# A change to a kernel

A Trainium2 kernel in raw Bass. Each change is traced through the code before it is run; then its result is given, and at the end why.

## The inputs

From the reference program:

~~~python
D_MODEL = 1024
BATCH = 1
SEQ = 1024
DEPTH = 1
N_META = 16
EPS = 1e-6
POOL_WINDOWS = (2, 4, 8, 16)
N_POOL_GROUPS = 4
D_POOL = D_MODEL // 2
POOL_GROUP = D_POOL // N_POOL_GROUPS
N_HEADS = 8
D_LAT = D_MODEL // 8
N_IDX_HEADS = 8
D_IDX = 32
INDEX_SCALE = (N_IDX_HEADS ** -0.5) * (D_IDX ** -0.5)
ATTN_SCALE = D_LAT ** -0.5
Q_BLOCK = 128
TOP_K_MAX = 256
D_CONV = D_MODEL // 2
CONV_WIDTH = 3
N_BRANCH = 3
D_FF = -(-8 * D_MODEL // (3 * 256)) * 256
SPLITS = (D_POOL, N_HEADS * D_LAT, D_LAT, N_IDX_HEADS * D_IDX, D_IDX,
          N_IDX_HEADS, D_CONV, D_CONV, D_CONV, N_BRANCH * D_MODEL)
N_IN = sum(SPLITS)
MEM_LEN = 256
HEAD_DIM = 64
CHUNK = 128
A_GROUPS = 4
A_WIDTH = D_MODEL // 2
A_GROUP_W = A_WIDTH // A_GROUPS
SWA_HEADS = 4
SWA_KV_HEADS = 2
SWA_WIDTH = SWA_HEADS * HEAD_DIM
SWA_KV_WIDTH = SWA_KV_HEADS * HEAD_DIM
WINDOW = 128
MEM_HEADS = 4
MEM_WIDTH = MEM_HEADS * HEAD_DIM
MIX_WIDTH = A_WIDTH + SWA_WIDTH + MEM_WIDTH
N_BUCKETS = 32
NEG = -1e30
def setup_inputs(seed=0):
    out = dict(first_inputs(seed))
    for name, value in second_inputs(seed + 1).items():
        if name != "x":
            out[name + "_2"] = value
    return out
def setup_inputs(seed=0):
    import zlib
    import numpy as np
    out = dict(_drawn_inputs(seed))
    spreads = {}
    factors = {'b_gate': 8.0,
     'kv_norm_g': 3.459,
     'mem_norm_g_2': 8.0,
     'v_norm_g_2': 17.576,
     'v_norm_b_2': 41.808,
     'attn_sinks_2': 129.772,
     'b_spatial_2': 5.51,
     'rel_bias_2': 28.044}
    for name, (base, spread) in spreads.items():
        noise = np.random.default_rng([zlib.crc32(name.encode()), seed]).standard_normal(out[name].shape)
        drawn = base * np.exp(spread * noise) if base else spread * noise
        out[name] = __import__('jax').numpy.asarray(drawn.astype(out[name].dtype))
    for name, factor in factors.items():
        out[name] = (out[name] * factor).astype(out[name].dtype)
    return out
~~~

## The kernel

This version passes the check below. Parts that the changes do not touch are left out, as marked.

~~~python
from contextlib import ExitStack
import numpy as np
import concourse.bass as bass
from concourse import mybir
ALU = mybir.AluOpType
ACT = mybir.ActivationFunctionType
F32 = mybir.dt.float32
F32R = mybir.dt.float32r
P = 128
D = 1024
KD = D // P
S = 1024
META = 16
T = S + META
# ... lines 15 to 20 left out
FC = D_FF // P
BANK = 512
NB = S // P
MEM = 256
DH = 64
# ... lines 26 to 31 left out
HALF = [(0, BANK), (BANK, BANK)]
# ... lines 33 to 47 left out
        tiles.extend((key, j) for j in range(n_tiles))
# ... lines 49 to 84 left out
        ticks.extend((key, j) for j in range(n))
# ... lines 86 to 120 left out
def build(nc, I, out, scratch):
# ... lines 122 to 129 left out
    AT2 = {key: PB2 + n for n, key in enumerate(PANELS2)}
    TICK2 = {key: L2 + n for n, key in enumerate(TICKS2)}
# ... lines 132 to 145 left out
        kind, m = key
        if kind == "wout":
            return I["w_out_2"][0][P * m:P * m + P, :]
        if kind in ("mk", "mv"):
# ... lines 150 to 155 left out
        kind, m = key
        cols = {"c": C0, "kw": KI0, "qi": QI0 + P * m, "u": U0 + P * m, "q": Q0 + P * m, "cb": CB0 + P * m,
                "cc": CC0 + P * m, "cu": CU0 + P * m, "g0": G0 + P * m, "g1": G0 + D + P * m, "g2": G0 + 2 * D + P * m}
        if kind in cols:
# ... lines 160 to 165 left out
    with ExitStack() as ctx:
# ... lines 167 to 174 left out
        x_hi = place("x_hi", [P, KD, T], F32R)
        x_lo = place("x_lo", [P, KD, T], F32R)
        W_RAW = at[0]
        w_raw = place("w_raw", [P, 2, KD * P], F32)
        w_hi = place("w_hi", [P, 2, KD * P], F32R)
        w_lo = place("w_lo", [P, 2, KD * P], F32R)
# ... lines 181 to 212 left out
        mx2 = place("mx2", [P, 2, 4], F32)
# ... lines 214 to 218 left out
        ST = at[0]
# ... lines 220 to 278 left out
        def xb(low, prod, k):
# ... lines 280 to 282 left out
            return (x_lo if low else x_hi)[:, m + k, t0:t0 + BANK]
# ... lines 284 to 298 left out
        def sr(low, s):
            k = s % SLOTS
            if s >= 5 * HJ - 1:
                return (x_lo if low else x_hi)[:, k, BANK:S]
            return x_hi[:, k, 0:BANK] if not low else x_lo[:, k, 0:BANK] if k < 4 else x_hi[:, k + 2, 0:BANK]
# ... lines 304 to 309 left out
        RS = 1152 + 2 * KD * T * 4 + 6 * KD * P * 4
# ... lines 311 to 344 left out
        bias = place("bias", [P, 4, 2 * P], F32, ST + 8 * S)
# ... lines 346 to 351 left out
        p_s = place("p_s", [P, 2, 4, 2 * P], F32, ST + 12 * S)
        p2_hi = place("p2_hi", [P, 2, BANK], F32R, ST + 20 * S)
        p2_lo = place("p2_lo", [P, 2, BANK], F32R, ST + 24 * S)
        z_s = place("z_s", [P, BANK], F32, RS + 32 * S)
# ... lines 356 to 359 left out
        ps = ctx.enter_context(nc.psum_tensor("ps", [P, 8, BANK], F32))
# ... lines 361 to 364 left out
        whi_done, wlo_done, lin_full, pair_full = sem("whi_done"), sem("wlo_done"), sem("lin_full"), sem("pair_full")
# ... lines 366 to 376 left out
        gate_done, y_done, gated, gate_used = sem("gate_done"), sem("y_done"), sem("gated"), sem("gate_used")
# ... lines 378 to 395 left out
        zt_done, b_done = sem("zt_done"), sem("b_done")
        mx_step, pn_step, pt_full = sem("mx_step"), sem("pn_step"), sem("pt_full")
# ... lines 398 to 405 left out
        SCORES = [(b, k0 + ch * w, w, hg) for b in range(NB) for k0, nch, w in pieces(b) for ch in range(nch) for hg in range(2)]
# ... lines 407 to 415 left out
        GROUPS = [(b, g) for b in range(NB) for g in range(2)]
# ... lines 417 to 459 left out
        zs_done, ZS_0 = gate_done, 4 * KD
        zcopy_done, ZCOPY_0 = y_done, 4 * KD
        e2_done, E2_0 = exp_done, 4 * len(GROUPS)
# ... lines 463 to 496 left out
        def released2(key, j):
            kind, m = key
            if kind == "z":
                return (zs_done, ZS_0 + 2 * (m - 4) + j + 1) if m >= 4 else (zcopy_done, ZCOPY_0 + 4 * m + j + 1)
# ... lines 501 to 507 left out
        LIN_AT = {key: n for n, key in enumerate(LINEAR2)}
        def lin_bank(key, j):
            kind, m = key
            return {"mk": 1 + m, "mv": 4 + m}.get(kind, LIN_AT[key, j] % 3)
        def up_released(key):
            kind, n = key
            return {"x2": (x2_copied, X2_0 + n + 1), "mem": (memlo_done, MEMLO_0 + 2 * n + 2), "wsp": (wtlo_done, WTLO_0 + 1),
# ... lines 515 to 520 stand in the diff
        def released(key, j):
            kind, m = key
            if kind in ("g0", "g2"):
                return gate_done, 2 * (m + (KD if kind == "g2" else 0)) + j + 1
            if kind in ("wa", "wc"):
                return y_done, 2 * (m + (KD if kind == "wc" else 0)) + j + 1
# ... lines 527 to 603 left out
        MX = 3 * NB
        def out_weights(k):
            if k < 2:
                p = AT2["wout", k]
                return w_hi[:, p % 2, :], w_lo[:, p % 2, :]
# ... lines 609 to 611 left out
        def _(sp):
# ... lines 613 to 617 left out
            def load(p, src):
                if p >= 2:
                    sp.wait_ge(wlo_done, p - 1)
                dst = w_raw[:, p % 2, 0:width(p)]
                sp.dma_start(dst.rearrange("p (k c) -> p k c", c=P) if len(src.shape) == 3 else dst, src).then_inc(raw_load[p % 2], 16)
# ... lines 623 to 708 left out
            def store_inner(j):
# ... lines 710 to 712 left out
                for k, src in enumerate((a[0], a_cmb[1], a_cmb[0], b[0], a_cmb[3], a_cmb[2], b[1])):
                    sp.dma_start(as_scratch[k, j], src[:, :]).then_inc(as_store[j % 2], 16)
            for n in range(FC):
# ... lines 716 to 731 left out
                else:
                    sp.wait_ge(wdt_done, WDT_DONE_0 + 4 * j + 4)
                    for k, src in enumerate((wt1[:, :], wdr[:, 0, :], wdr[:, 1, :], wdr[:, 2, :])):
                        sp.dma_start(wt_scratch[k, j], src).then_inc(wt_store, 16)
# ... lines 736 to 739 left out
            for s in range(STEPS):
# ... lines 741 to 761 left out
                if s in PANEL_STEPS:
                    key = PANELS2[PANEL_STEPS.index(s)]
                    load(AT2[key], second_source(key))
# ... lines 765 to 780 left out
            for key in PANELS2[6:]:
                load(AT2[key], second_source(key))
                if key == ("sq", 0):
                    sp.wait_ge(skf_done, SKF_0 + 4)
                    sp.dma_start(kd_f[DH:P, 0, :], kd_f[0:DH, 0, :]).then_inc(kd_copies, 16)
                    sp.dma_start(kd_f[0:DH, 1, :], kd_f[DH:P, 1, :]).then_inc(kd_copies, 16)
                if key == ("wout", 2):
                    for n in range(4):
                        sp.wait_ge(x2_store[n], 32)
                    sp.wait_ge(lg_full, LG_0 + len(UNITS2))
                    sp.dma_start(x2_tok[:, :, :], x2_scratch.rearrange("(r p) d -> p r d", p=P)).then_inc(x2_load, 16)
                    sp.wait_ge(pt_full, len(TURN_AT))
                    sp.dma_start(pg[:, :], I["post_norm_g_2"][0].partition_broadcast(P)).then_inc(pg_load, 16)
                    sp.wait_ge(pv_full, PV_0 + len(UNITS2))
# ... lines 795 to 802 left out
        def _(pe):
# ... lines 804 to 809 left out
            def product(key, rhs_hi, rhs_lo, chunks, kd=KD, extra=None, ready=None, behind=None):
                p = PANEL_AT[key]
                s = p % 2
                pe.wait_ge(wlo_done, p + 1)
                for j, (t0, n) in enumerate(chunks):
# ... lines 815 to 825 left out
                    mm.then_inc(lin_full, 1)
# ... lines 827 to 861 left out
            def first_tile(kind, j, group, between=None):
                p = PANEL_AT[kind, 0]
                pe.wait_ge(wlo_done, p + 1)
                pe.wait_ge(xlo_done, KD * group + KD)
                b, (t0, n) = open_tile(TILE_AT[(kind, 0), j]), FULL[j]
                for k in range(KD):
# ... lines 868 to 870 left out
                    if k == KD - 1:
                        mm.then_inc(lin_full, 1)
# ... lines 873 to 884 left out
            for j, (t0, w) in enumerate(FULL):
                b = open_tile(TILE_AT[("csum", 0), j])
                pe.wait_ge(csq_done, j + 1)
                pe.matmul(ps[:, b, 0:w], ones[:, :], c_sq[:, t0:t0 + w], start=True, stop=True).then_inc(lin_full, 1)
# ... lines 889 to 892 left out
            mm.then_inc(lin_full, 1)
            def scores(n):
                blk, k0, w, hg = SCORES[n]
# ... lines 896 to 910 left out
            for m in range(4):
                scored_product("u", m, FULL)
                if m == 2:
                    pe.wait_ge(cn_done, 1)
                    for j, (t0, tiles, _) in enumerate(XGROUPS):
# ... lines 916 to 918 left out
                        mm.then_inc(lin_full, 1)
# ... lines 920 to 922 left out
            pe.wait_ge(wlo_done, p + 1)
            for g in range(4):
                pe.wait_ge(pooled_done, g + 1)
                for j, (t0, w) in enumerate(HALF):
# ... lines 927 to 929 left out
                    mm.then_inc(lin_full, 1)
# ... lines 931 to 958 left out
            def dense(i, parts=(0, 1)):
                key, j = BEHIND[i]
                p, n = PANEL_AT[key], TILE_AT[key, j]
                if 0 in parts:
                    pe.wait_ge(wlo_done, p + 1)
# ... lines 964 to 976 left out
                for k in [k for part in parts for k in range(4 * part, 4 * part + 4)]:
                    for e, (w, r) in enumerate(((w_hi, x_hi), (w_hi, x_lo), (w_lo, x_hi))):
                        mm = pe.matmul(ps[:, tile_bank(key, j), :], w[:, p % 2, P * k:P * k + P], r[:, k, t0:t0 + BANK],
                                       start=k == 0 and e == 0, stop=k == KD - 1 and e == 2)
                if 1 in parts:
                    mm.then_inc(lin_full, 1)
# ... lines 983 to 995 left out
            def weigh(g, r):
# ... lines 997 to 1002 left out
                elif r == 0 and g >= 1:
# ... lines 1004 to 1030 left out
            for m in range(KD):
                product(("wb1", m), x_hi, x_lo, [(BANK, BANK)])
# ... lines 1033 to 1037 left out
            def norm_spread(h):
                pe.wait_ge(diag_done, 4 * h + 4)
                pe.matmul(ps[:, 6 - h, :], ones[:, :], n_diag[:, HALF[h][0]:HALF[h][0] + BANK], start=True, stop=True).then_inc(rs_full, 1)
            for h in range(2):
                for m in range(KD):
                    product(("wo%d" % h, m), x_hi, x_lo, [HALF[h]], ready=KD * h if m == 0 else None)
# ... lines 1044 to 1123 left out
            def final_norm_spread(h, b):
                pe.wait_ge(diag_done, 8 + 4 * h + 4)
                pe.matmul(ps[:, b, :], ones[:, :], n_diag[:, HALF[h][0]:HALF[h][0] + BANK], start=True, stop=True).then_inc(rs_full, 1)
            def linear(key, j, rhs_hi, rhs_lo, t0, n, inside=None):
                p = AT2[key]
                at = LIN_AT[key, j]
                pe.wait_ge(wlo_done, p + 1)
                if at >= 3:
                    pe.wait_ge(*released2(*LINEAR2[at - 3]))
                for k in range(KD):
                    if key == ("au", 0):
                        pe.wait_ge(nlo_odd if k % 2 else nlo_even, 4 * j + k // 2 + 1)
                    for i, (wt, r) in enumerate(((w_hi, rhs_hi), (w_hi, rhs_lo), (w_lo, rhs_hi))):
                        mm = pe.matmul(ps[:, lin_bank(key, j), 0:n], wt[:, p % 2, P * k:P * k + P], r[:, k, t0:t0 + n],
                                       start=k == 0 and i == 0, stop=k == KD - 1 and i == 2)
                    if inside is not None and k == KD // 2:
                        inside()
                mm.then_inc(lin_full, 1)
# ... lines 1142 to 1145 left out
            for s in range(STEPS):
# ... lines 1147 to 1155 left out
                if s in (5 * HJ + 1, 5 * HJ + 3):
                    pe.wait_ge(dn_done, 16)
                    linear(("mk", (s - 5 * HJ) // 2), 0, memt_hi, memt_lo, 0, MEM)
                if s in (6 * HJ + 1, 6 * HJ + 3):
                    pe.wait_ge(dn_done, 24)
                    linear(("mv", (s - 6 * HJ) // 2), 0, memt_hi, memt_lo, 0, MEM)
            def panel2(key):
                for j, (t0, w) in enumerate(HALF):
                    linear(key, j, x_hi, x_lo, t0, w)
# ... lines 1165 to 1171 left out
            def both_panels(j, t0):
                at = [LIN_AT[("au", m), j] for m in range(2)]
                for m in range(2):
                    pe.wait_ge(wlo_done, AT2["au", m] + 1)
                    pe.wait_ge(*released2(*LINEAR2[at[m] - 3]))
                for k in range(KD):
                    pe.wait_ge(nlo_odd if k % 2 else nlo_even, 4 * j + k // 2 + 1)
                    for m in range(2):
                        for i, (wt, r) in enumerate(((w_hi, x_hi), (w_hi, x_lo), (w_lo, x_hi))):
                            mm = pe.matmul(ps[:, at[m] % 3, :], wt[:, AT2["au", m] % 2, P * k:P * k + P], r[:, k, t0:t0 + BANK],
                                           start=k == 0 and i == 0, stop=k == KD - 1 and i == 2)
                        if k == KD - 1:
                            mm.then_inc(lin_full, 1)
# ... lines 1185 to 1187 left out
            linear(("au", 0), 0, x_hi, x_lo, 0, BANK)
# ... lines 1189 to 1204 left out
            linear(("au", 1), 0, x_hi, x_lo, 0, BANK)
# ... lines 1206 to 1226 left out
            for m in range(4):
                linear(("av", m), 0, x_hi, x_lo, 0, BANK, (lambda: turn_values(2 * m - 1)) if m else None)
                linear(("av", m), 1, x_hi, x_lo, BANK, BANK)
                turn_values(2 * m)
            linear(("au", 2), 0, x_hi, x_lo, 0, BANK, lambda: turn_values(7))
# ... lines 1232 to 1235 left out
            linear(("au", 2), 1, x_hi, x_lo, BANK, BANK)
            spatial(0)
            linear(("au", 3), 0, x_hi, x_lo, 0, BANK)
            spatial(1)
            spatial(2)
            linear(("au", 3), 1, x_hi, x_lo, BANK, BANK)
            spatial(3)
            spatial(4)
            linear(("sk", 0), 0, x_hi, x_lo, 0, BANK)
            spatial(5)
            spatial(6)
            linear(("sk", 0), 1, x_hi, x_lo, BANK, BANK)
            spatial(7)
            panel2(("sv", 0))
# ... lines 1250 to 1255 left out
            for kind in ("sq", "mq"):
                for m in range(2):
                    panel2((kind, m))
            for m in range(4, 7):
                panel2(("z", m))
            pe.wait_ge(sqlo_done, SQLO_0 + 4)
            pe.wait_ge(mqlo_done, MQLO_0 + 4)
            pe.wait_ge(kdlo_done, KDLO_0 + 1)
            pe.wait_ge(mklo_done, MKLO_0 + 2)
            pe.wait_ge(svlo_done, SVLO_0 + 4)
            pe.wait_ge(sp_sum, SPSUM_0 + 8)
# ... lines 1267 to 1282 stand in the diff
                pe.wait_ge(pn_done, PN_0 + 4 * n + 4)
                for kc in key_chunks(n):
                    if n >= 1 and (n - 1, kc) in TURN_AT:
                        pe.wait_ge(p2lo_done, P2LO_0 + TURN_AT[n - 1, kc] + 1)
                    for h in range(4):
                        mm = pe.transpose(ps[:, 6 + kc, P * h:P * h + P], p_s[:, n % 2, 2 * (h % 2) + h // 2, P * kc:P * kc + P], ident[:, :])
                    mm.then_inc(pt_full, 1)
            def values2(n):
                blk, kind = UNITS2[n]
                if n >= 1:
                    pe.wait_ge(pvg_done, 2 * n)
                pe.wait_ge(p2lo_done, P2LO_0 + TURN_AT[n, 1] + 1)
                for c in range(2):
                    chunks = key_chunks(n)
                    for kc in chunks:
                        if kind:
                            v_hi, v_lo = mv_hi[:, kc, P * c:P * c + P], mv_lo[:, kc, P * c:P * c + P]
                        else:
                            v_hi, v_lo = vd_hi[:, blk - 1 + kc, c, :], vd_lo[:, blk - 1 + kc, c, :]
                        for i, (a, r) in enumerate(((v_hi, p2_hi), (v_hi, p2_lo), (v_lo, p2_hi))):
# ... lines 1303 to 1317 stand in the diff
                for i, (y, w) in enumerate(((x_hi, hi), (x_lo, hi), (x_hi, lo))):
                    mm = pe.matmul(ps[:, b, :], y[:, k, P * b:P * b + P], w[:, half * BANK:half * BANK + BANK],
                                   start=k == 0 and i == 0, stop=k == KD - 1 and i == 2)
                return mm
            for k in range(KD):
                pe.wait_ge(wlo_done, AT2["wout", k] + 1)
                pe.wait_ge(ylob_done if k % 2 else yloa_done, (YLOB_0 if k % 2 else YLOA_0) + k // 2 + 1)
                for b in ((0, 1, 2, 4, 5, 6, 7, 3) if k == 0 else range(NB)):
                    if k == 0 and b == 3:
                        pe.wait_ge(pvg_done, 2 * len(UNITS2))
                    mm = out_step(0, k, b)
                    if k == KD - 1:
                        mm.then_inc(lin_full, 1)
            for b in range(NB):
# ... lines 1332 to 1334 left out
                mm.then_inc(lin_full, 1)
        @block.scalar
        def _(act):
            def split(p):
# ... lines 1339 to 1341 left out
                if p >= 2:
                    act.wait_ge(lin_full, through(p - 2))
                act.copy(w_hi[:, p % 2, 0:width(p)], w_raw[:, p % 2, 0:width(p)]).then_inc(whi_done, 1)
            def split_behind(key):
                split(PANEL_AT[key] + 2)
            def tile(key, j):
                act.wait_ge(lin_full, TILE_AT[key, j] + 1)
# ... lines 1349 to 1395 left out
            for m in range(2):
                for j, (t0, w) in enumerate(HALF):
# ... lines 1398 to 1433 left out
            def store(kind, m, func, done, stores, dram, bias):
# ... lines 1435 to 1437 left out
                for j, (t0, w) in enumerate(HALF):
                    rectified(kind, m, j, 0)
                    b = tile((kind, m), j)
                    act.activation(ring[:, m % 2, t0:t0 + w], ps[:, b, :], func, bias=bias).then_inc(done, 1)
# ... lines 1442 to 1453 left out
            for g in range(4):
                for j, (t0, w) in enumerate(HALF):
# ... lines 1456 to 1464 left out
            def branch(g, w, i, base):
                for m in range(KD):
                    if base + m >= 2:
                        act.wait_ge(gate_used, base + m - 1)
                    for j, (t0, n) in enumerate(HALF):
                        b = tile((g, m), j)
                        act.activation(stage[:, m % 2, t0:t0 + n], ps[:, b, :], ACT.Sigmoid,
                                       bias=v("b_gate", KD * i + m)).then_inc(gate_done, 1)
                    split_behind((g, m))
                    for j, (t0, n) in enumerate(HALF):
# ... lines 1475 to 1479 left out
            for m in range(4):
# ... lines 1481 to 1491 left out
                for j, (t0, w) in enumerate(HALF):
# ... lines 1493 to 1505 left out
            def exp(g, h):
                nk = block_keys(GROUPS[g][0])
                act.wait_ge(nm_done, 4 * g + h + 1)
                act.activation(logit[:, g % 2, h, 0:nk], logit[:, g % 2, h, 0:nk], ACT.Exp, bias=neg_max[:, g % 2, h:h + 1],
                               scale=ATTN_SCALE, accum_out=row_sum[:, g % 2, h:h + 1]).then_inc(exp_done, 1)
            def evict(i):
                key, j = BEHIND[i]
                m = key[1]
                if key[0] == "g1":
# ... lines 1515 to 1517 left out
                    act.activation(g1_ring[:, m % 2, half(j)], ps[:, b, :], ACT.Sigmoid, bias=v("b_gate", KD + m)).then_inc(g1_done, 1)
# ... lines 1519 to 1567 left out
            for j, (t0, w) in enumerate(HALF):
                if j:
                    act.wait_ge(lin_full, TILE_AT[("wb1", KD - 1), 0] + 1)
# ... lines 1571 to 1575 left out
            def squares(h, m):
                if m >= 2:
                    act.wait_ge(acca_done, 7 * h + max(m - 2, 1))
                elif h:
# ... lines 1580 to 1671 left out
            def tile2(key, j):
                act.wait_ge(lin_full, TICK2[key, j] + 1)
                return lin_bank(key, j)
# ... lines 1675 to 1678 left out
            def behind2(key):
                split(AT2[key] + 2)
# ... lines 1681 to 1685 left out
            def memory_panel(n):
                kind, m = (("mk", 0), ("mk", 1), ("mv", 0), ("mv", 1))[n]
                b = tile2((kind, m), 0)
# ... lines 1689 to 1696 left out
            def normed_high(q):
                m, (t0, w) = q % KD, HALF[q // KD]
# ... lines 1699 to 1727 left out
            for s in range(STEPS):
# ... lines 1729 to 1766 left out
                if s in SPLIT_STEPS:
                    split(AT2[PANELS2[SPLIT_STEPS.index(s)]])
            def v_tile(m, j):
                t0, w = HALF[j]
                b = tile2(("av", m), j)
# ... lines 1772 to 1779 left out
            def u_tile(m, j):
                t0, w = HALF[j]
                b = tile2(("au", m), j)
                act.activation(yz[:, m, t0:t0 + w], ps[:, b, :], ACT.Gelu_apprx_tanh).then_inc(au_done, 1)
            def u_panel(m):
                for j in range(2):
                    u_tile(m, j)
                behind2(("au", m))
# ... lines 1788 to 1822 left out
            for m in range(2):
                u_tile(m, 1)
                behind2(("au", m))
            residual(12)
            for m in range(4):
# ... lines 1828 to 1831 left out
                behind2(("av", m))
# ... lines 1833 to 1840 left out
            for n in range(2):
                b = up(("flip", n))
                act.copy(bias[:, n:n + 3:2, :], ps[:, b, :].rearrange("p (h k) -> p h k", h=2)).then_inc(bias_done, 1)
            u_tile(2, 1)
            behind2(("au", 2))
# ... lines 1846 to 1849 left out
            for j, (t0, w) in enumerate(HALF):
                b = tile2(("sk", 0), j)
                for c in range(2):
                    act.copy(kd_f[DH * c:DH * c + DH, c, t0:t0 + w], ps[DH * c:DH * c + DH, b, :]).then_inc(skf_done, 1)
            behind2(("sk", 0))
            act.wait_ge(sp_done, SP_0 + 8)
            for j, (t0, w) in enumerate(HALF):
                b = tile2(("sv", 0), j)
                act.copy(sv_f[:, t0:t0 + w], ps[:, b, :]).then_inc(svf_done, 1)
            behind2(("sv", 0))
            for n in range(2):
                b = up(("svt", n))
                for u in range(2):
                    act.copy(vd_hi[:, 4 * n:4 * n + 4, :, DH * u:DH * u + DH],
                             ps[:, b, :].rearrange("p (b c d) -> p b c d", b=4, c=2)).then_inc(svhi_done, 1)
            for kind, hi, done in (("sq", sq_hi, sqhi_done), ("mq", mq_hi, mqhi_done)):
                for m in range(2):
                    for j, (t0, w) in enumerate(HALF):
                        b = tile2((kind, m), j)
                        act.copy(hi[:, m, t0:t0 + w], ps[:, b, :]).then_inc(done, 1)
                    behind2((kind, m))
            act.wait_ge(kd_copies, 32)
            act.copy(kd_hi[:, :, :], kd_f[:, :, :]).then_inc(kdhi_done, 1)
            act.wait_ge(kdlo_done, KDLO_0 + 1)
            act.wait_ge(svlo_done, SVLO_0 + 4)
            def exps2(n):
# ... lines 1876 to 1885 stand in the diff
                    act.activation(se2[:, n % 2, :], se2[:, n % 2, :], ACT.Exp).then_inc(b_done, 1)
            for m in range(4, 8):
# ... lines 1888 to 1893 stand in the diff
            def y_high(m):
                act.wait_ge(zt_done, min(2 * m + 2, NB))
# ... lines 1896 to 1924 stand in the diff
                if k < 4:
                    act.wait_ge(lg_full, LG_0 + len(UNITS2))
                else:
                    act.wait_ge(yloa_done, YLOA_0 + (2 if k < 6 else 4))
                    act.wait_ge(ylob_done, YLOB_0 + (2 if k < 6 else 4))
                act.copy(out_weights(k)[0], w_raw[:, p % 2, :]).then_inc(whi_done, 1)
            for m in range(2, 4):
                y_high(m)
            out_high(2)
            y_high(4)
            y_high(5)
            out_high(3)
            y_high(6)
            y_high(7)
            for k in range(4, KD):
                out_high(k)
            for b in range(NB):
                act.wait_ge(lin_full, TICK2[("wout", KD - 1), b] + 1)
# ... lines 1943 to 1948 left out
            for b in range(NB):
                act.wait_ge(lin_full, TICK2[("wout", KD - 1), NB + b] + 1)
# ... lines 1951 to 1958 left out
        def _(dve):
# ... lines 1960 to 1979 left out
            for t0, tiles, w in XGROUPS:
                for c in range(KD):
                    dve.wait_ge(xhi_done, n + 1)
                    dve.scalar_tensor_tensor(out=x_lo[:, c, t0:t0 + w], in0=ps[:, 4 + n % 4, 0:w], scalar=v("norm1_g", c),
                                             in1=x_hi[:, c, t0:t0 + w], op0=ALU.mult, op1=ALU.subtract).then_inc(xlo_done, 1)
                    n += 1
            for m in range(2):
                for j, (t0, w) in enumerate(HALF):
# ... lines 1988 to 1992 left out
            for j, (t0, w) in enumerate(FULL):
                dve.wait_ge(lin_full, TILE_AT[("csum", 0), j] + 1)
# ... lines 1995 to 2011 left out
            for n, (blk, k0, w, hg) in enumerate(SCORES):
                a = SC_AT[blk] + k0
# ... lines 2014 to 2055 left out
            def mask(g, h):
# ... lines 2057 to 2062 left out
                for pc, (k0, nch, w) in enumerate(pieces(blk)):
                    n = base + h * ncp + pc
                    a = SC_AT[blk] + k0
# ... lines 2066 to 2068 left out
                    dve.tensor_tensor_reduce(wide(logit[:, g % 2, h, k0:k0 + nch * w], nch), pair(n, nch, w),
# ... lines 2070 to 2085 left out
            def gated_half(h, m):
# ... lines 2087 to 2089 left out
                dve.wait_ge(lin_full, TILE_AT[key, 0] + 1)
# ... lines 2091 to 2095 left out
            def attended(c):
                dve.wait_ge(ofhi_done, OFHI_0 + c + 1)
                dve.tensor_tensor(x_lo[:, c, 0:BANK], o_f[:, c, :], x_hi[:, c, 0:BANK], ALU.subtract).then_inc(oflo_odd, 1)
# ... lines 2099 to 2103 left out
            for g, (blk, hg) in enumerate(GROUPS):
# ... lines 2105 to 2117 left out
                if blk >= 4:
                    dve.wait_ge(ohi_done, g + 1)
                    dve.tensor_tensor(x_lo[:, 4 * hg:4 * hg + 4, P * blk:P * blk + P],
# ... lines 2121 to 2126 left out
            def mixed_low(j, m):
                dve.wait_ge(mhi_done, KD * j + m + 1)
                dve.tensor_tensor(x_lo[:, m, half(j)], mh[j][:, m, :], x_hi[:, m, half(j)], ALU.subtract).then_inc(mlo_done, 1)
# ... lines 2130 to 2141 left out
            def combined_weights(n):
# ... lines 2143 to 2147 left out
                elif n == 2:
                    dve.wait_ge(*low_w(10))
                elif n:
# ... lines 2151 to 2196 left out
            for h in range(2):
                for m in range(KD):
# ... lines 2199 to 2201 left out
                    dve.wait_ge(lin_full, TILE_AT[key, 0] + 1)
# ... lines 2203 to 2289 left out
            def normed_low(q):
                m, (t0, w) = q % KD, HALF[q // KD]
                dve.wait_ge(nhi_done, q + 1)
                dve.tensor_tensor(x_lo[:, m, t0:t0 + w], normed_tile(q), x_hi[:, m, t0:t0 + w], ALU.subtract).then_inc(nlo_odd, 1)
            def normed_chunk(q):
                m, (t0, w) = q % KD, HALF[q // KD]
# ... lines 2296 to 2317 left out
            def gate_up_pair(n):
# ... lines 2319 to 2324 left out
                for i in range(7):
                    q = 7 * n + i
                    if i == at("P6"):
# ... lines 2328 to 2331 left out
                        elif n == 2:
# ... lines 2333 to 2352 left out
            def down_sums(p):
                for f in range(4):
# ... lines 2355 to 2359 left out
                    elif p == 2:
# ... lines 2361 to 2460 left out
            def ln_stats(n):
# ... lines 2462 to 2467 left out
                for g in range(4):
                    dve.wait_ge(ln_step, 10 * (n // 2) + 4 * (n % 2) + g + 1)
                    dve.bn_aggr(bag[:, n % 2, g, :], bst[:, n % 2, g, :]).then_inc(mx_step if g < 3 else vn_ready, 1)
# ... lines 2471 to 2508 left out
            for n in range(2):
                for u in range(2):
                    dve.wait_ge(svhi_done, SVHI_0 + 2 * n + 2)
                    o = vd_hi[:, 4 * n:4 * n + 4, :, DH * u:DH * u + DH]
                    dve.tensor_tensor(vd_lo[:, 4 * n:4 * n + 4, :, DH * u:DH * u + DH],
                                      ps[:, ub(("svt", n)), :].rearrange("p (b c d) -> p b c d", b=4, c=2), o, ALU.subtract).then_inc(svlo_done, 1)
            for kind, hi, lo, hi_done, before, lo_done in (("sq", sq_hi, sq_lo, sqhi_done, SQHI_0, sqlo_done), ("mq", mq_hi, mq_lo, mqhi_done, MQHI_0, mqlo_done)):
                for m in range(2):
                    for j, (t0, w) in enumerate(HALF):
                        dve.wait_ge(hi_done, before + 2 * m + j + 1)
                        dve.tensor_tensor(lo[:, m, t0:t0 + w], ps[:, lb((kind, m), j), :], hi[:, m, t0:t0 + w], ALU.subtract).then_inc(lo_done, 1)
            dve.wait_ge(bias_done, BIAS_0 + 2)
            dve.wait_ge(sink_done, 1)
            def maxima(n):
                blk, kind = UNITS2[n]
                s_ = n % 2
# ... lines 2525 to 2542 stand in the diff
                dve.tensor_tensor(se2[:, s_, :], sink[:, :], mx2[:, s_, :], ALU.subtract).then_inc(mx_step2, 1)
                dve.tensor_scalar(nm2[:, s_, :], mx2[:, s_, :], -1.0, None, ALU.mult).then_inc(nm2_done, 1)
            def normed(n):
                blk, kind = UNITS2[n]
                s_ = n % 2
                k0 = P if n == 0 else 0
                dve.wait_ge(e2_done, E2_0 + 4 * n + 4)
                if not kind:
                    dve.wait_ge(b_done, blk + 1)
                    dve.tensor_tensor(rs2[:, s_, :], rs2[:, s_, :], se2[:, s_, :], ALU.add).then_inc(pn_step, 1)
                    dve.wait_ge(pn_step, 3 * blk + 1)
                dve.reciprocal(rs2[:, s_, :], rs2[:, s_, :]).then_inc(pn_step, 1)
                dve.wait_ge(pn_step, 3 * blk + 2 + kind)
                for h in range(4):
# ... lines 2557 to 2562 stand in the diff
                dve.wait_ge(zg_done, i + 1)
                dve.tensor_tensor(yz[:, m, t0:t0 + BANK], yz[:, m, t0:t0 + BANK], z_s[:, :], ALU.mult).then_inc(zt_done, 1)
            def gated_values(n):
                blk, kind = UNITS2[n]
                dve.wait_ge(pv_full, PV_0 + n + 1)
                o = ps[:, 3, :].rearrange("p (c u t) -> p c u t", c=2, u=2)
                for u in range(2):
                    y = yz[DH * u:DH * u + DH, 4 + 2 * kind:6 + 2 * kind, P * blk:P * blk + P]
                    dve.tensor_tensor(y, y, o[DH * u:DH * u + DH, :, u, :], ALU.mult).then_inc(pvg_done, 1)
            def y_low(m):
# ... lines 2573 to 2590 stand in the diff
            gated_values(len(UNITS2) - 1)
            z_product(NB - 1)
            for m in range(2, KD, 2):
                y_low(m)
            dve.wait_ge(pg_load, 16)
            for b in range(NB):
# ... lines 2597 to 2614 left out
        def _(pool):
# ... lines 2616 to 2628 left out
            def split(p):
# ... lines 2630 to 2633 left out
                pool.tensor_tensor(w_lo[:, p % 2, 0:n], w_raw[:, p % 2, 0:n], w_hi[:, p % 2, 0:n], ALU.subtract).then_inc(wlo_done, 1)
# ... lines 2635 to 2642 left out
            def sums(g):
# ... lines 2644 to 2646 left out
                src, shift = u_s[:, g % 2], 1
                for i in range(g + 1):
# ... lines 2649 to 2651 left out
                    pool.tensor_tensor(dst[:, lead:T], src[:, lead:T], src[:, lead - shift:T - shift], ALU.add).then_inc(pool_step, 1)
                    src, shift = dst, 2 * shift
# ... lines 2654 to 2695 left out
            for g in range(4):
                for j, (t0, w) in enumerate(HALF):
# ... lines 2698 to 2741 left out
            def attended(c):
                pool.wait_ge(ofhi_done, OFHI_0 + c + 1)
                pool.tensor_tensor(x_lo[:, c, 0:BANK], o_f[:, c, :], x_hi[:, c, 0:BANK], ALU.subtract).then_inc(oflo_even, 1)
# ... lines 2745 to 2767 left out
            def behind2(key):
                split(AT2[key] + 2)
            def normed_low(q):
                m, (t0, w) = q % KD, HALF[q // KD]
                pool.wait_ge(nhi_done, q + 1)
                pool.tensor_tensor(x_lo[:, m, t0:t0 + w], normed_tile(q), x_hi[:, m, t0:t0 + w], ALU.subtract).then_inc(nlo_even, 1)
# ... lines 2774 to 2858 left out
            def with_residual(p, pieces):
                for f in pieces:
# ... lines 2861 to 2866 left out
                    src = {3: d1[:, f, :], 4: d4[f], 5: d4[f], 6: d2[:, f, :]}[p]
                    pool.tensor_tensor(mix[:, m, half(h)], mix[:, m, half(h)], src, ALU.add).then_inc(pre_done, 1)
# ... lines 2869 to 2932 left out
            def y_low(m):
                pool.wait_ge(yhi_done, YHI_0 + m + 1)
                pool.tensor_tensor(x_lo[:, m, 0:S], yz[:, m, :], x_hi[:, m, 0:S], ALU.subtract).then_inc(ylob_done, 1)
            def out_low(k):
                p = AT2["wout", k]
                pool.wait_ge(whi_done, p + 1)
                pool.tensor_tensor(out_weights(k)[1], w_raw[:, p % 2, :], out_weights(k)[0], ALU.subtract).then_inc(wlo_done, 1)
# ... lines 2940 to 2958 left out
def kernel(**inputs):
# ... lines 2960 to 2962 left out
    arrays, I = {}, {}
# ... lines 2964 to 2966 left out
        I[name] = nc.dram_tensor(f"in_{name}", a.shape, mybir.dt.from_np(a.dtype), kind="ExternalInput").ap()
# ... lines 2968 to 2970 left out
    scratch = {name: nc.dram_tensor(f"{name}_scratch", (KD, P, S), F32, kind="Internal").ap() for name in ("q", "g1")}
    scratch["h"] = nc.dram_tensor("h_scratch", (KD, P, S), F32, kind="Internal").ap()
    scratch["xt"] = nc.dram_tensor("xt_scratch", (KD, P, T), F32, kind="Internal").ap()
    scratch["as"] = nc.dram_tensor("as_scratch", (7, FC // 2, P, BANK), F32, kind="Internal").ap()
    scratch["wt"] = nc.dram_tensor("wt_scratch", (4, FC // 2, P, BANK), F32, kind="Internal").ap()
    scratch["x2"] = nc.dram_tensor("x2_scratch", (S, D), F32, kind="Internal").ap()
    scratch["rb"] = nc.dram_tensor("rb_scratch", (4, SWA_SPAN), F32, kind="Internal").ap()
    build(nc, I, out, scratch)
    return run_bass_kernel_spmd(nc, [arrays], core_ids=[0]).results[0]["out_0"]
~~~

## The check

Each version is built for the chip and then run in the instruction-level simulator with its race detector on. The run must end, and the outputs must be finite and agree with the reference within bounds. A version can fail by a data race, a semaphore race, a deadlock, NaN or inf, wrong values, a read of memory that it has not written, or a refusal by the build. The simulator fills memory that was never written with NaN and refuses most reads of bytes that still belong to an earlier tile.

## Change 1, to the kernel above

~~~diff
--- before.py
+++ after.py
@@ -515,6 +515,8 @@
                     "rb": (rb_done, RB_0 + 1), "av": (vn_sub, VSUB_0 + 4 * n + 4), "flip": (bias_done, BIAS_0 + n + 1),
                     "mvt": (mvtlo_done, MVTLO_0 + 1), "sp": (sp_sum, SPSUM_0 + n + 1), "svt": (svlo_done, SVLO_0 + 2 * n + 2)}[kind]
         UNITS2 = [(b, kind) for b in range(NB) for kind in range(2)]
+        def logit_bank(n):
+            return 1 if n and n % 2 == 0 else 4
         def key_chunks(n):
             return [1] if n == 0 else [0, 1]
         TURN_AT = {t: i for i, t in enumerate((n, kc) for n in range(len(UNITS2)) for kc in key_chunks(n))}
@@ -1267,16 +1269,18 @@
             pe.wait_ge(mvtlo_done, MVTLO_0 + 1)
             def logits2(n):
                 blk, kind = UNITS2[n]
-                if n >= 1 and kind:
-                    pe.wait_ge(mx_step, MX + 4 * (n // 2) + 1)
-                elif n >= 1:
-                    pe.wait_ge(e2_done, E2_0 + 4 * n)
+                if n == 1:
+                    pe.wait_ge(e2_done, E2_0 + 4)
+                elif n == 2:
+                    pe.wait_ge(zs_done, ZS_0 + 7)
+                elif n >= 3:
+                    pe.wait_ge(e2_done, E2_0 + 4 * n - 4)
                 q_parts, k_parts = ((mq_hi, mq_lo), (mk_hi, mk_lo)) if kind else ((sq_hi, sq_lo), (kd_hi, kd_lo))
                 a, z = (0, MEM) if kind else (P * max(blk - 1, 0), P * blk + P)
                 for c, (i, (x, y)), u in [(c, e, u) for c in range(2) for e in enumerate(((0, 0), (0, 1), (1, 0))) for u in range(2)]:
                         r0, h = DH * u, 2 * c + u
                         o = 2 * P * c + 2 * P - (z - a)
-                        mm = pe.matmul(ps[:, 4 + h % 2, o:o + z - a], q_parts[x][r0:r0 + DH, c, P * blk:P * blk + P],
+                        mm = pe.matmul(ps[:, logit_bank(n) + h % 2, o:o + z - a], q_parts[x][r0:r0 + DH, c, P * blk:P * blk + P],
                                        k_parts[y][r0:r0 + DH, c, a:z], start=i == 0, stop=i == 2)
                 mm.then_inc(lg_full, 1)
             def turn2(n):
@@ -1303,15 +1307,34 @@
                             mm = pe.matmul(ps[:, 3, 2 * P * c:2 * P * c + 2 * P], a, r[:, kc, 2 * P * c:2 * P * c + 2 * P],
                                            start=kc == chunks[0] and i == 0, stop=kc == chunks[-1] and i == 2)
                 mm.then_inc(pv_full, 1)
+            def z_quarter(n):
+                key, t0, o = ("z", n // 4), 2 * P * (n % 4), 2 * P * (n % 2)
+                p = AT2[key]
+                pe.wait_ge(wlo_done, p + 1)
+                if n < 2:
+                    pe.wait_ge(zs_done, ZS_0 + 8)
+                else:
+                    pe.wait_ge(zcopy_done, ZCOPY_0 + n - 1)
+                for k in range(KD):
+                    for i, (wt, r) in enumerate(((w_hi, x_hi), (w_hi, x_lo), (w_lo, x_hi))):
+                        mm = pe.matmul(ps[:, 0, o:o + 2 * P], wt[:, p % 2, P * k:P * k + P], r[:, k, t0:t0 + 2 * P],
+                                       start=k == 0 and i == 0, stop=k == KD - 1 and i == 2)
+                mm.then_inc(lin_full, 1)
             logits2(0)
-            panel2(("z", 7))
+            linear(("z", 7), 0, x_hi, x_lo, *HALF[0])
+            logits2(1)
+            linear(("z", 7), 1, x_hi, x_lo, *HALF[1])
+            logits2(2)
             for n in range(len(UNITS2)):
-                if n + 1 < len(UNITS2):
-                    logits2(n + 1)
-                turn2(n)
+                if n + 1 == len(UNITS2):
+                    z_quarter(n)
                 if n >= 1:
                     values2(n - 1)
-                linear(("z", n // 4), n % 4, x_hi, x_lo, 2 * P * (n % 4), 2 * P)
+                turn2(n)
+                if n + 1 < len(UNITS2):
+                    z_quarter(n)
+                if n + 3 < len(UNITS2):
+                    logits2(n + 3)
             values2(len(UNITS2) - 1)
             def out_step(half, k, b):
                 hi, lo = out_weights(k)
@@ -1876,10 +1899,10 @@
                 blk, kind = UNITS2[n]
                 k0 = P if n == 0 else 0
                 act.wait_ge(nm2_done, NM2_0 + n + 1)
-                if n >= 2 and kind:
+                if n >= 2:
                     act.wait_ge(pt_full, TURN_AT[n - 2, 1] + 1)
                 for h in range(4):
-                    src = ps[:, 4 + h // 2, 2 * P * (h % 2):2 * P * (h % 2) + 2 * P] if kind else p_s[:, n % 2, h, k0:2 * P]
+                    src = ps[:, logit_bank(n) + h // 2, 2 * P * (h % 2) + k0:2 * P * (h % 2) + 2 * P]
                     act.activation(p_s[:, n % 2, h, k0:2 * P], src, ACT.Exp, bias=nm2[:, n % 2, h:h + 1], scale=DH ** -0.5 if kind else 1.0,
                                    accum_out=rs2[:, n % 2, h:h + 1]).then_inc(e2_done, 1)
                 if not kind:
@@ -1888,6 +1911,8 @@
                 if m == 7:
                     exps2(0)
                 for j, (t0, w) in enumerate(HALF):
+                    if m == 7 and j == 1:
+                        exps2(1)
                     b = tile2(("z", m), j)
                     act.activation(yz[:, m, t0:t0 + w], ps[:, b, :], ACT.Silu).then_inc(zs_done, 1)
                 behind2(("z", m))
@@ -1896,29 +1921,32 @@
                 if m >= 4:
                     act.wait_ge(pvg_done, 2 * len(UNITS2))
                 act.copy(x_hi[:, m, 0:S], yz[:, m, :]).then_inc(yhi_done, 1)
+            def z_copied(n):
+                act.wait_ge(lin_full, TICK2[("z", n // 4), n % 4] + 1)
+                if n >= 2 and n % 2 == 0:
+                    act.wait_ge(zt_done, n // 2)
+                o = 2 * P * (n % 2)
+                act.copy(z_s[:, o:o + 2 * P], ps[:, 0, o:o + 2 * P]).then_inc(zcopy_done, 1)
             for n in range(len(UNITS2)):
-                if n % 2 == 0:
-                    exps2(n + 1)
+                if n + 1 == len(UNITS2):
+                    z_copied(n)
+                    y_high(0)
                 for kc in key_chunks(n):
                     act.wait_ge(pt_full, TURN_AT[n, kc] + 1)
                     if n >= 1:
                         act.wait_ge(pv_full, PV_0 + n)
                     act.copy(p2_hi[:, kc, :], ps[:, 6 + kc, :]).then_inc(p2hi_done, 1)
-                if n % 2 and n + 1 < len(UNITS2):
-                    exps2(n + 1)
-                m, j = n // 4, n % 4
-                b = tile2(("z", m), j)
-                if n >= 2 and n % 2 == 0:
-                    act.wait_ge(zt_done, n // 2)
-                act.copy(z_s[:, 2 * P * (n % 2):2 * P * (n % 2) + 2 * P], ps[:, b, 0:2 * P]).then_inc(zcopy_done, 1)
-                if n + 1 == len(UNITS2):
-                    y_high(0)
+                if n + 2 < len(UNITS2):
+                    exps2(n + 2)
+                if n + 1 < len(UNITS2):
+                    z_copied(n)
+                else:
                     y_high(1)
                 if n % 2:
                     act.wait_ge(zcopy_done, ZCOPY_0 + n + 1)
                     act.activation(z_s[:, :], z_s[:, :], ACT.Silu).then_inc(zg_done, 1)
-                if j == 3:
-                    behind2(("z", m))
+                if n % 4 == 3:
+                    behind2(("z", n // 4))
             def out_high(k):
                 p = AT2["wout", k]
                 act.wait_ge(raw_load[p % 2], 16 * (p // 2 + 1))
@@ -2525,18 +2553,17 @@
                 k0 = P if n == 0 else 0
                 first = MX + 4 * (n // 2) + (3 if kind else 0)
                 dve.wait_ge(lg_full, LG_0 + n + 1)
-                lg = ps[:, 4:6, :].rearrange("p u (c k) -> p (u c) k", c=2)
+                b = logit_bank(n)
+                lg = ps[:, b:b + 2, :].rearrange("p u (c k) -> p (u c) k", c=2)
                 if kind:
                     dve.tensor_reduce(mx2[:, s_, :], lg, mybir.AxisListType.X, ALU.max).then_inc(mx_step, 1)
                     dve.wait_ge(mx_step, first + 1)
                     dve.tensor_scalar(nm2[:, s_, :], mx2[:, s_, :], -(DH ** -0.5), None, ALU.mult).then_inc(nm2_done, 1)
                     return
-                if n >= 2:
-                    dve.wait_ge(pt_full, TURN_AT[n - 2, 1] + 1)
-                dve.scalar_tensor_tensor(out=p_s[:, s_, :, k0:2 * P], in0=lg[:, :, k0:2 * P], scalar=DH ** -0.5, in1=bias[:, :, k0:2 * P],
+                dve.scalar_tensor_tensor(out=lg[:, :, k0:2 * P], in0=lg[:, :, k0:2 * P], scalar=DH ** -0.5, in1=bias[:, :, k0:2 * P],
                                          op0=ALU.mult, op1=ALU.add).then_inc(mx_step, 1)
                 dve.wait_ge(mx_step, first + 1)
-                dve.tensor_reduce(mx2[:, s_, :], p_s[:, s_, :, k0:2 * P], mybir.AxisListType.X, ALU.max).then_inc(mx_step, 1)
+                dve.tensor_reduce(mx2[:, s_, :], lg[:, :, k0:2 * P], mybir.AxisListType.X, ALU.max).then_inc(mx_step, 1)
                 dve.wait_ge(mx_step, first + 2)
                 dve.tensor_tensor(mx2[:, s_, :], mx2[:, s_, :], sink[:, :], ALU.max).then_inc(mx_step, 1)
                 dve.wait_ge(mx_step, first + 3)
@@ -2557,6 +2584,7 @@
                     dve.tensor_scalar(p_s[:, s_, h, k0:2 * P], p_s[:, s_, h, k0:2 * P], rs2[:, s_, h:h + 1], None, ALU.mult).then_inc(pn_done, 1)
             maxima(0)
             normed(0)
+            maxima(1)
             dve.wait_ge(zs_done, ZS_0 + 8)
             def z_product(i):
                 m, t0 = i // 2, BANK * (i % 2)
@@ -2573,18 +2601,18 @@
                 dve.wait_ge(yhi_done, YHI_0 + m + 1)
                 dve.tensor_tensor(x_lo[:, m, 0:S], yz[:, m, :], x_hi[:, m, 0:S], ALU.subtract).then_inc(yloa_done, 1)
             for n in range(len(UNITS2)):
-                if n + 1 < len(UNITS2):
-                    maxima(n + 1)
+                if n + 2 < len(UNITS2):
+                    maxima(n + 2)
                 if n >= 1:
                     gated_values(n - 1)
+                if n >= 2 and n % 2 == 0:
+                    z_product(n // 2 - 1)
                 for kc in key_chunks(n):
                     t = TURN_AT[n, kc]
                     dve.wait_ge(p2hi_done, P2HI_0 + t + 1)
                     if n >= 1:
                         dve.wait_ge(pv_full, PV_0 + n)
                     dve.tensor_tensor(p2_lo[:, kc, :], ps[:, 6 + kc, :], p2_hi[:, kc, :], ALU.subtract).then_inc(p2lo_done, 1)
-                if n >= 2 and n % 2 == 0:
-                    z_product(n // 2 - 1)
                 if n + 1 < len(UNITS2):
                     normed(n + 1)
             y_low(0)
~~~

### Trace

1. Hunks in order.
 - `logit_bank(n)`: banks 4-5 for n=0 and odd n, banks 1-2 for even n ≥ 2.
 - `logits2`: new waits on `e2_done` and `zs_done`, and a new output bank.
 - `z_quarter`: z quarters move to bank 0, columns 0:256 or 256:512, with a new `zcopy_done` wait. The PE loop is reordered and logits run three units ahead.
 - `exps2`: source is PSUM for both kinds, and the `pt_full` wait now covers both.
 - ACT: `exps2(1)` moves into z7, `z_copied` is added, and the loop is reordered.
 - DVE: the bias sum is written in place in PSUM and a `pt_full` wait goes. `maxima` runs two ahead and `z_product` moves earlier.

2. Which banks did z7 use? `lin_bank` is `LIN_AT % 3`, and the building of LINEAR2 is not printed. Counted from the PE calls, mk/mv give 4 entries, au 8, av 8, sk 2, sv 2, sq 4, mq 4 and z4..z7 8. So (z7,1) is index 39, bank 0; (z7,0) is 38, bank 2; (z6,1) is 37, bank 1. `logits2(2)` waits for ZS_0+7, which frees banks 1 and 2. `z_quarter(0)` waits for ZS_0+8, which frees bank 0. The count agrees with the constants.

3. Logit reuse. `logits2(3)` waits for e2 8, so exps 0 and 1 are done and banks 4-5 are free. `logits2(4)` waits for 12, exps 0..2, freeing banks 1-2. `logits2(15)` waits for 56, exps 0..13. Unit 1 waits for e2 4 before overwriting unit 0. DVE reads precede each exp through `nm2_done`. Logits are therefore exclusive by bank.

4. In-place bias sum. `scalar_tensor_tensor` has one PSUM tensor input and an SBUF `bias`, with 4-byte output, which is legal for VectorE. The view's index u*2+c matches `h // 2`, `h % 2` in the exp source. For n=0 the matmul writes the upper 128 columns of each 256, and k0=128 is applied in the max and the exp. The next group there has `start=True`, so the engine write does not leak into it. `p_s` gets all the columns that are transposed.

5. Small slots. `maxima(n+2)` rewrites `nm2`, `mx2` and `se2` in slot n%2. It waits for lg_full of n+2, whose matmuls waited for e2 4n+4, so exps(n) has finished reading. `normed(n)` also ran earlier and waited for `b_done`. `exps2(n+2)` rewrites `p_s` and `rs2` after pt_full TURN_AT[n,1]+1, which follows `pn_done`. `mx_step` still runs 3+1 per pair: n=1 waits for MX+4 after three earlier increments. `pn_step` order is unchanged. These hold.

6. Deadlock, first trips. PE runs L0, z7.0, L1 (e2 4), z7.1, L2 (zs 7). ACT runs exps 0, silu z7.0, exps 1, silu z7.1. DVE runs maxima 0, normed 0, maxima 1. Each wait names earlier work. Middle n=8: DVE maxima(10) needs L10, issued at PE n=7. ACT exps(10) needs turn(8). `z_copied(8)` needs zt 4, from `z_product(3)` in DVE trip 8, which needs zg 4 from ACT trip 7. Last: `z_quarter(15)` precedes values2(14), needing zcopy 14, given by trips 0..13. ACT `z_copied(15)` then proceeds. No cycle appears.

7. Weights and `x_hi`. Quarter order in `lin_full` stays 0..15, so the TICK2 thresholds match. `behind2` follows each fourth copy, after the last read of that panel. `y_high(0)` overwrites `x_hi` only after `z_copied(15)` has waited for the final quarter's matmuls. Sound.

8. Bank 0 sharing. Can PE write it while ACT reads it? `z_quarter(1)` writes columns 256:512 and waits only for ZS_0+8. `z_copied(0)` reads columns 0:256 of `ps[:, 0, ...]` on the same 128 partitions. Other edges before quarter 1: L3 needs e2 8, values2(0) needs p2lo, and turn2(1) needs pn_done 8. ACT trip 0 is p2 copy, `exps2(2)`, then `z_copied(0)`. pn_done 8 needs only e2 8 and the p2 copy of unit 0, so none of these edges contains `z_copied(0)`.

9. Middle trip: `z_quarter(8)` waits for ZCOPY_0+7, meaning copies 0..6. Copy 7 may still be reading bank 0 columns 256:512 while quarter 8 writes 0:256. turn2(8) needs normed(8), hence exps(8) from ACT trip 6, and p2lo of unit 7, whose ACT copy precedes `z_copied(7)`. So copy 7 is unordered with quarter 8. Last: quarter 15 waits for copies 0..13, and copy 14 is free to overlap it. The bytes are disjoint, but the Trainium skill's PSUM page makes the unit bank × 32-partition quadrant: a TensorE write and a ScalarE read at disjoint columns still raise `PSUM_COLLISION`. The removed `linear` had waited for the release of a whole rotating bank.

10. Does older code respect that unit? The svt read waits for `svhi_done` 2n+2 for both u, so both ACT copies leave the bank before DVE reads. That fits ordering by bank. How finely the race detector compares PSUM accesses is not shown.

11. Another loosened edge. `logits2(15)` formerly waited for the bias sum of unit 14 and now waits only for exps 13. SP loads `x2_tok` after lg_full 16. Whether `x2_tok` overlaps `bias` is in left-out lines, so no finding rests on it. The output product is safe: bank 0 follows `z_copied(15)` through `y_high(0)` and `yloa_done`, bank 3 waits for pvg, banks 6-7 for p2lo, and the logit banks follow the final exps through values2(15).

12. Weighing. Data flow, counts and slots close. The one printed fault is the unordered PE write and ACT read in bank 0, first possible at quarter 1 against copy 0. It counts if accesses are compared by bank, and is harmless in values if compared by bytes. The forecast is a PSUM bank conflict, with real doubt about the detector's granularity.

Verdict before the run: it fails with a data race (chance of passing: 42 in 100).

### Result

The version failed with a data race.

~~~text
PsumBankConflict: PSUM bank conflict (core 0): PE WRITE(ps) and the earlier Activation READ(ps) both use PSUM bank 0, partitions 0-31, and nothing orders them: the earlier instruction is Activation instruction #1293 and engine PE is only synchronized with Activation instructions through #1287.
Prior Instruction I-17364 : ACT TensorCopy wait:S[lin_full]>=238 out=[dt.float32@z_s_236_set:[[512, 128], [1, 256]]] in=[dt.float32@ps_set:[[4096, 128], [1, 256]]]  update:S[y_done]++1
Current Instruction I-12421 :  PE Matmult wait:S[gate_done]>=40 out=[dt.float32@ps_set+256:[[4096, 128], [1, 256]]] in=[dt.float32r@x_hi_49_set+256:[[8320, 128], [1, 256]], dt.float32r@w_hi_52_set+1024:[[2048, 128], [1, 128]]] start_tensor_calc=True stop_tensor_calc=False tile_size=(128, 128) tile_position=(0, 0) 
~~~

## Trying a fix

Steps 8, 9 and 12 found it. The message's PE write at `ps_set+256`, waiting for `gate_done>=40`, is `z_quarter(1)`; Activation #1293 is `z_copied(0)`, beyond #1287. The `n < 2` and `ZCOPY_0 + n - 1` waits must count the immediately preceding copy, for every quarter.

~~~diff
--- before.py
+++ after.py
@@ -1312,8 +1312,8 @@
                 p = AT2[key]
                 pe.wait_ge(wlo_done, p + 1)
-                if n < 2:
+                if n == 0:
                     pe.wait_ge(zs_done, ZS_0 + 8)
                 else:
-                    pe.wait_ge(zcopy_done, ZCOPY_0 + n - 1)
+                    pe.wait_ge(zcopy_done, ZCOPY_0 + n)
                 for k in range(KD):
                     for i, (wt, r) in enumerate(((w_hi, x_hi), (w_hi, x_lo), (w_lo, x_hi))):
~~~

Quarter n now waits for copies 0 to n-1, so no copy can read bank 0 while PE writes it. The new wait closes no cycle: `z_copied(n - 1)` needs only turns, values and logits that PE issues earlier, including copy 14 before quarter 15. The remaining risk is an edge the bank fault hid, likely the `x2_tok` load against `bias` if the left-out placement of `x2_tok` overlaps `bias`. Passing is favoured. Chance of passing: 81 in 100.

The patched version passed the check.

The pass confirms the cure: copy n-1 ends before quarter n writes bank 0, in the simulator; the patched version was not run on a chip. Given up is overlap of copy n-1 with quarter n. "for every quarter" is false: quarter 0 has no preceding copy and waits for `ZS_0 + 8`. "needs only turns, values and logits" is false: `z_copied(n - 1)` also waits for quarter n-1 through `lin_full`. The `x2_tok` risk guessed at left-out lines.

## Why change 1 failed

The deciding rule is from the Trainium skill's PSUM page: engines must be ordered per bank and 32-partition quadrant, even at disjoint columns. Before change 1 the quarters rotated over three banks, and `released2` guarded each bank's reuse. A chip could meet the fault too: by that page an overlap raises `PSUM_COLLISION`, and colliding reads mostly return wrong data.

The trace in hindsight. The forecast of the trace was right. Steps 8 and 9 decided it, down to quarter 1 against copy 0.

Step 8 is false in "pn_done 8 needs only e2 8 and the p2 copy of unit 0". DVE first waits for `ZS_0 + 8` and runs `maxima(2)`, which needs the third `lg_full`. Its "waits only for ZS_0+8" is false too: `z_quarter(1)` also waits for `wlo_done`, at the count that quarter 0 had already waited for. None of these waits covers `z_copied(0)`.

The first result settles the granularity doubt of steps 10 and 12: the checker compares two engines' PSUM accesses by bank and partitions. Step 11's question about `x2_tok` and `bias` rested on left-out lines. The patched version keeps that wait, and the simulator accepted it.

To carry over. When a change packs two halves of a ping-pong into one PSUM bank, check that the accesses of any two engines to that bank are ordered wherever they share a 32-partition quadrant, whichever columns they touch.
